# A change to a kernel

A Trainium2 kernel in raw Bass. Each change is traced through the code before it is run; then its result is given, and at the end why.

## The inputs

From the reference program:

~~~python
D_MODEL = 1024
BATCH = 1
SEQ = 256
DEPTH = 2
DEC_BATCH = 8
DEC_SEQ = 1
PAST_LEN = 1024
PAGE_SIZE = 128
HEAD_DIM = 64
D_MIX = D_MODEL
A_HEADS = 4
A_WIDTH = A_HEADS * HEAD_DIM
A_BRANCHES = ((128, 1), (512, 4), (2048, 16))
A_WIN = max(w for w, _ in A_BRANCHES)
B_HEADS = 8
B_KV_HEADS = 2
B_GROUP = B_HEADS // B_KV_HEADS
B_WIDTH = B_HEADS * HEAD_DIM
B_KV_WIDTH = B_KV_HEADS * HEAD_DIM
CMP_BLK = 32
SEL_BLK = 64
CMP_PER_SEL = SEL_BLK // CMP_BLK
N_SEL = 16
B_WIN = 512
FORCE_BONUS = 16.0
C_WIDTH = D_MIX - A_WIDTH - B_WIDTH
C_BLOCKS = 4
C_BLK = C_WIDTH // C_BLOCKS
CONV_W = 4
LRU_C = 8.0
D_FF = 2816
ALPHA = (2 * DEPTH) ** 0.25
BETA = (8 * DEPTH) ** -0.25
ROPE_THETA = 10000.0
Q_BLK = 128
EPS = 1e-5
SCALE = HEAD_DIM ** -0.5
IN_SPLITS = (A_WIDTH, A_WIDTH, A_WIDTH, B_WIDTH, B_KV_WIDTH, B_KV_WIDTH, B_KV_WIDTH, B_KV_WIDTH, B_KV_WIDTH, B_KV_WIDTH, 3 * B_HEADS, C_WIDTH, C_WIDTH)
IN_IS_VALUE = (0, 0, 1, 0, 0, 1, 0, 1, 0, 1, 0, 0, 0)
~~~

The reference program's inputs, by name, type and shape:

~~~text
x_prompt: float32 [1, 256, 1024]
x_sample: float32 [8, 1, 1024]
cache_a_kv: float32 [2, 8, 1024, 2, 4, 64]
cache_bc_kv: float32 [2, 80, 128, 2, 2, 64]
cache_bs_kv: float32 [2, 80, 128, 2, 2, 64]
cache_bw_kv: float32 [2, 8, 512, 2, 2, 64]
state_c_h: float32 [2, 8, 256]
state_c_conv: float32 [2, 8, 3, 256]
page_table: int32 [8, 8]
w_in: float32 [2, 1024, 2584]
b_gate: float32 [2, 24]
cmp_wk: float32 [2, 32, 64]
cmp_wv: float32 [2, 32, 64]
out_g_a: float32 [2, 256]
out_g_b: float32 [2, 512]
out_g_c: float32 [2, 256]
conv_w: float32 [2, 4, 256]
conv_b: float32 [2, 256]
lru_wr: float32 [2, 4, 64, 64]
lru_br: float32 [2, 256]
lru_wi: float32 [2, 4, 64, 64]
lru_bi: float32 [2, 256]
lru_lam: float32 [2, 256]
w_out: float32 [2, 1024, 1024]
ln_g: float32 [2, 3, 1024]
ln_b: float32 [2, 3, 1024]
ffn_wg: float32 [2, 2, 1024, 2816]
ffn_wu: float32 [2, 2, 1024, 2816]
ffn_wd: float32 [2, 2, 2816, 1024]
~~~

## The kernel

This version passes the check below. Parts that the changes do not touch are left out, as marked.

~~~python
from contextlib import ExitStack
import concourse.bass as bass
from concourse import mybir
P = 128
D_MODEL = 1024
SEQ = 256
DEPTH = 2
DEC = 8
PAST = 1024
PAGE = 128
PAGES = PAST // PAGE
HD = 64
D_FF = 2816
# ... lines 14 to 22 left out
TOK = SEQ + DEC
KC = D_MODEL // P
FC = D_FF // P
TT = SEQ // P
N_TOKEN_MAJOR = 2048
N_GATES = 24
C_COL = N_TOKEN_MAJOR + N_GATES
AQ, AK, AV, BQ, BC, BS, BW = 0, 256, 512, 768, 1280, 1536, 1792
SLOTS = 3
SLOT = 4096
GROUP = 256
FFN_GROUPS = D_FF // GROUP
FFN_USES = FFN_GROUPS + KC
MIX_USES = 5 + 2
LAYER_USES = 2 * FFN_USES + MIX_USES
assert LAYER_USES % SLOTS == 0
WIN_USE, WOUT_USE = FFN_USES, FFN_USES + 5
LOOPED = FFN_GROUPS // SLOTS
HALF = DEC // 2
RING = HALF
RING_W = PAGES * 256 + 4 * 256 + 2 * 512
# ... lines 44 to 53 left out
V_START = KC + DEPTH
V_LAYER = 2 + 12 + 1 + 3 + 5 + 1 + 1 + 2 * (2 * HALF + 3 + 3)
A_LAYER = 2 + 4 + 5 + 2 * (1 + 10) + 2 * 2 * HALF
# ... lines 57 to 75 left out
    def next(self, sem, by=1):
# ... lines 77 to 80 left out
def build(nc, x_prompt, x_sample, cache_a_kv, cache_bc_kv, cache_bs_kv, cache_bw_kv, state_c_h, state_c_conv,
# ... lines 82 to 87 left out
    with ctx:
# ... lines 89 to 92 left out
        def rounded(name, over, first, shape):
            return nc.alloc_sbuf_tensor_at(name, shape, F32R, offset=placed[over] + 4 * first)
        def sem(name):
            return ctx.enter_context(nc.semaphore(name))
        consts = sb("consts", [P, TABLE_COLS])
        weights = sb("weights", [P, SLOTS, SLOT])
        ring = sb("ring", [P, RING, RING_W])
# ... lines 100 to 106 left out
        gate_w = sb("gate_w", [P, KC, N_GATES])
# ... lines 108 to 114 left out
        shared = sb("shared", [P, 12560])
        at = [0]
        def carve(cols, reset=None):
# ... lines 118 to 128 left out
        feats = carve(10 * TOK).rearrange("p (c t) -> p c t", c=10)
# ... lines 130 to 165 left out
        samples = z_flat[0:DEC, 0:2048]
        def table_of(name, rows_=P):
            a, b = TABLE[name]
# ... lines 169 to 176 stand in the diff
            a = free_ring[0]
            free_ring[0] += cols
            assert free_ring[0] <= RING_W
            return ring[:, SLOTS, a:a + cols]
        carve_ring(KC * TOK)
# ... lines 182 to 188 stand in the diff
            return weights[:, k % SLOTS, half_of(k, half)]
# ... lines 190 to 196 stand in the diff
            return weights[:, k % SLOTS, :]
        def rows_of(t):
            if t < TT:
                return P, slice(t * P, (t + 1) * P), tokens[:, t, :]
            return DEC, slice(SEQ, TOK), samples
        banks = [ctx.enter_context(nc.psum_tensor(f"bank{i}", [P, 512], F32)) for i in range(8)]
        consts_in, table_in, x_in, rows_in, page_in = sem("consts_in"), sem("table_in"), sem("x_in"), sem("rows_in"), sem("page_in")
        small_in, gate_w_in, lru_w_in = sem("small_in"), sem("gate_w_in"), sem("lru_w_in")
        landed = [sem(f"landed{i}") for i in range(SLOTS)]
        ring_in = [sem(f"ring_in{i}") for i in range(RING)]
        ring_used = sem("ring_used")
        bc_in = [sem(f"bc_in{i}") for i in range(2)]
        bc_weighted, bc_used = sem("bc_weighted"), sem("bc_used")
        cleared, warm_ready, eps_ready = sem("cleared"), sem("warm_ready"), sem("eps_ready")
        v_full, v_free = sem("v_full"), sem("v_free")
        a_full, a_free = sem("a_full"), sem("a_free")
        s_full, s_free = sem("s_full"), sem("s_free")
        gate_full, up_full, silu_done, hidden_done = sem("gate_full"), sem("up_full"), sem("silu_done"), sem("hidden_done")
        y_full, z_done, sq_done, stat_done = sem("y_full"), sem("z_done"), sem("sq_done"), sem("stat_done")
        lam_ready, lam_exp, var_done, std_done, norm_done, x_ready = sem("lam_ready"), sem("lam_exp"), sem("var_done"), sem("std_done"), sem("norm_done"), sem("x_ready")
        tok_ready, gates_raw, gates_ready = sem("tok_ready"), sem("gates_raw"), sem("gates_ready")
        xc_ready, gate_r, lru_f, lru_s, gelu_ready, finals_ready = (
            sem("xc_ready"), sem("lru_gates"), sem("lru_f"), sem("lru_s"), sem("gelu_ready"), sem("finals_ready"))
        prod_ready, cmp_ready, masked, exps, probs_ready, pv_done = (
            sem("prod_ready"), sem("cmp_ready"), sem("masked"), sem("exps"), sem("probs_ready"), sem("pv_done"))
# ... lines 222 to 227 stand in the diff
        s_masked, s_exps, imp_ready, s_probs, s_pt, outs_ready, sub_done, mean_done = (
            sem("s_masked"), sem("s_exps"), sem("imp_ready"), sem("s_probs"), sem("s_pt"),
            sem("outs_ready"), sem("sub_done"), sem("mean_done"))
        rms_sq, rms_stat, rms_std, yn_ready = sem("rms_sq"), sem("rms_stat"), sem("rms_std"), sem("yn_ready")
        vec, act_own = sem("vector_step"), sem("scalar_step")
        stage_ready, rows_stored, states_stored, y_stored = (
            sem("stage_ready"), sem("rows_stored"), sem("states_stored"), sem("y_stored"))
        state_ready = sem("state_ready")
# ... lines 236 to 249 stand in the diff
            bc_count, ring_count = [0], [0]
            sp.dma_start(pt_sb[:, :], page_table.rearrange("b p -> (b p)").unsqueeze(0)).then_inc(page_in, 16)
            sp.dma_start(stage[:, 0:TT, :], x_prompt[0].rearrange("(t p) d -> p t d", p=P)).then_inc(x_in, 16)
# ... lines 253 to 272 stand in the diff
                for dst, src in parts:
                    sp.dma_start(dst, src).then_inc(landed[k % SLOTS], 16)
            def ffn_parts(l, j, k, col):
                dst = slot(k).rearrange("p (w c f) -> p w c f", w=2, c=KC)
                return [(dst[:, i, :, :], w[l, j].rearrange("(c p) f -> p c f", p=P)[:, :, col])
                        for i, w in enumerate((ffn_wg, ffn_wu))]
            def load_ring(l, b, parts=range(4)):
                s = b % RING
                for part in parts:
                    if part == 0:
                        ring_count[0] += 1
                        if ring_count[0] > RING:
                            sp.wait_ge(ring_used, ring_count[0] - RING)
                    if part < 2:
                        for p in range(part * 4, part * 4 + 4):
                            page = sp.value_load(pt_sb[0:1, b * PAGES + p:b * PAGES + p + 1], min_val=0, max_val=n_pool - 1)
                            sp.dma_start(ring[:, s, p * 256:(p + 1) * 256],
                                         cache_bs_kv[l, bass.ds(page, 1)].rearrange("o r a h d -> (o r) (a h d)"))\
                                .then_inc(ring_in[s], 16)
                    if part == 2:
                        sp.dma_start(ring[:, s, 2048:3072].rearrange("p (t n) -> p t n", t=4),
                                     cache_bw_kv[l, b].rearrange("(t p) a h d -> p t (a h d)", p=P)).then_inc(ring_in[s], 16)
                    if part == 3:
                        rows_a = cache_a_kv[l, b].rearrange("r a h d -> r (a h d)")
                        sp.dma_start(ring[:, s, 3072:3584], rows_a[PAST - P:PAST, :]).then_inc(ring_in[s], 16)
                        sp.dma_start(ring[0:96, s, 3584:4096],
                                     rows_a[512:896, :].rearrange("(p s) n -> p s n", s=4)[:, 0, :]).then_inc(ring_in[s], 16)
                        sp.dma_start(ring[96:P, s, 3584:4096],
                                     rows_a[0:512, :].rearrange("(p s) n -> p s n", s=16)[:, 0, :]).then_inc(ring_in[s], 16)
            def load_bc(l, b, part):
                n = bc_count[0]
                bc_count[0] += 1
                if n >= 2:
                    sp.wait_ge(bc_used, n - 1)
# ... lines 307 to 312 left out
            def ffn(l, j, base):
                for g in range(SLOTS):
                    load_slot(l, base + g, ffn_parts(l, j, base + g, slice(g * GROUP, (g + 1) * GROUP)))
                    if l + j + g == 0:
                        sp.dma_start(consts[:, 2 * P:], table[:, 2 * P:]).then_inc(table_in, 16)
                with sp.Fori(1, LOOPED) as i:
                    for s in range(SLOTS):
                        sp.wait_ge(up_full, (2 * l + j) * FC + 2 * (s - SLOTS + 1) + i * (2 * SLOTS))
                        for dst, src in ffn_parts(l, j, base + s, bass.ds(i * (SLOTS * GROUP) + s * GROUP, GROUP)):
                            sp.dma_start(dst, src).then_inc(landed[(base + s) % SLOTS], 16)
# ... lines 323 to 330 left out
            for l in range(DEPTH):
                ffn(l, 0, 0)
                w = w_in[l].rearrange("(c p) n -> p c n", p=P)
                def load_w_in(g):
                    col = slice((g - 1) * 512, g * 512) if g else slice(C_COL, C_COL + 512)
                    dst = slot(WIN_USE + g).rearrange("p (c n) -> p c n", c=KC)
                    load_slot(l, WIN_USE + g, [(dst[:, a:a + 4, :], w[:, a:a + 4, col]) for a in (0, 4)])
# ... lines 338 to 347 stand in the diff
                    sp.wait_ge(v_full, V_START + (l - 1) * V_LAYER + 15)
                sp.dma_start(gate_w[:, :, :], w[:, :, N_TOKEN_MAJOR:C_COL]).then_inc(gate_w_in, 16)
                load_w_in(1)
                load_w_in(2)
                load_pages(2, 5)
                load_w_in(3)
# ... lines 354 to 360 stand in the diff
                    col = slice(g * 512, (g + 1) * 512)
                    rows_b = wo[256:768, col].rearrange("(k g d) n -> k d g n", k=2, g=4)
                    load_slot(l, WOUT_USE + g, [
                        (dst[:, 0:2, :], wo[0:256, col].rearrange("(c p) n -> p c n", p=P)),
                        (dst[0:HD, 2:6, :], rows_b[0]), (dst[HD:P, 2:6, :], rows_b[1]),
                        (dst[:, 6:8, :], wo[768:1024, col].rearrange("(c p) n -> p c n", p=P))])
                for b in range(HALF, DEC):
                    load_ring(l, b)
                sp.wait_ge(mix_ready, l + 1)
                ffn(l, 1, WOUT_USE + 2)
        @block.gpsimd
        def _(pool):
# ... lines 373 to 394 left out
            for l in range(DEPTH):
# ... lines 396 to 400 left out
                pool.dma_start(gate_bias[:, l, :], b_gate[l].unsqueeze(0).to_broadcast([P, N_GATES])).then_inc(small_in, 16)
            def subtract_mean(n):
                pool.wait_ge(mean_done, n + 1)
                for c in pool_chunks(n):
                    nc.gpsimd.tensor_tensor(z[:, c, :], z[:, c, :], mean_sb[:, :], ALU.subtract).then_inc(sub_done, 1)
            for l in range(DEPTH):
# ... lines 407 to 421 left out
                for col, width, out_p, out_s in ((AK, 512, a_prompt, a_sample), (BC, 256, bc_prompt, bc_sample),
# ... lines 423 to 427 left out
                    pool.dma_start(dst, tokens[:, :, col:col + width]).then_inc(rows_stored, 16)
                    pool.dma_start(out_s[l, :, 0].rearrange("b a h d -> b (a h d)"),
                                   samples[:, col:col + width]).then_inc(rows_stored, 16)
                subtract_mean(3 * l + 1)
                subtract_mean(3 * l + 2)
            for half in range(2):
                col = slice(half * 512, (half + 1) * 512)
                pool.wait_ge(stage_ready, 3 * (half + 1))
                pool.dma_start(y_prompt[0].rearrange("(t p) d -> p t d", p=P)[:, :, col], stage[:, 0:TT, col]).then_inc(y_stored, 16)
                pool.dma_start(y_sample.rearrange("b s d -> (b s) d")[:, col], stage[0:DEC, TT, col]).then_inc(y_stored, 16)
            pool.wait_ge(rows_stored, 16 * 8 * DEPTH)
            pool.wait_ge(states_stored, 16 * 4 * DEPTH)
            pool.wait_ge(y_stored, 64)
        @block.tensor
        def _(pe):
# ... lines 443 to 458 left out
            mm = nc.tensor.matmul
# ... lines 460 to 463 left out
            for c in range(KC):
                out = bank_v()
                for t in range(3):
                    r, col, _ = rows_of(t)
                    last = nc.tensor.transpose(out[:, col], stage[0:r, t, c * P:(c + 1) * P], ident[0:r, 0:r])
                last.then_inc(v_full, 1)
            def turn_rows():
                pe.wait_ge(rows_in, 16 * 15 * DEPTH)
                for l in range(DEPTH):
                    out = bank_v()
                    nc.tensor.transpose(out[:, 0:72], rows[0:72, 2 * l, :], ident[0:72, 0:72])
                    nc.tensor.transpose(out[:, 128:192], rows[0:64, 2 * l + 1, :], ident[0:64, 0:64]).then_inc(v_full, 1)
            def wait_x(l, phase, c=KC - 1):
                pe.wait_ge(x_ready, KC * (3 * l + phase) + c + 1)
            def ffn(l, j, base):
                f = 2 * l + j
                pe.wait_ge(v_free, made.now("v tiles"))
                def group(k, done, n0):
                    for q in range(2):
                        if not isinstance(n0, int) or f or n0 + q >= 2:
                            pe.wait_ge(hidden_done, n0 + (f * FC + q - 1))
                        for i, full in ((0, gate_full), (1, up_full)):
                            if q == 0:
                                pe.wait_ge(low_done, done + (i + 1))
# ... lines 488 to 505 stand in the diff
                    pe.wait_ge(table_in, 16)
# ... lines 507 to 513 stand in the diff
                            if g == 0:
                                pe.wait_ge(hidden_ready, f * FC + c + 1)
                            last = product(out, wh[:, i, :], wl[:, i, :], hidden_high[:, c, :], hidden_low[:, c, :],
                                           c == 0, c == FC - 1)
                    return last
                residual(3 * l + 2 * j, down)
            def product(out, w_high, w_low, v_high, v_low, start, stop):
                mm(out, w_low, v_high, start=start, stop=False)
                mm(out, w_high, v_low, start=False, stop=False)
                return mm(out, w_high, v_high, start=False, stop=stop)
            def residual(n, y_chunk):
                def stats(g):
                    pe.wait_ge(sq_done, n * KC + g + 1)
                    mm(banks[6][:, 0:TOK], mean_w, z[:, g, :], start=(g == 0), stop=(g == KC - 1), skip_group_check=True)
                    mm(banks[7][:, 0:TOK], mean_w, ln_squares[:, g % 2, :], start=(g == 0), stop=(g == KC - 1),
                       skip_group_check=True).then_inc(stat_done, 1)
                for g in range(KC):
                    if g >= 2:
                        pe.wait_ge(z_done, n * KC + g - 1)
                    y_chunk(g, banks[4 + g % 2][:, 0:TOK]).then_inc(y_full, 1)
# ... lines 534 to 536 left out
            def mix(l):
                compressed = [0]
                def compress():
                    m = compressed[0]
                    compressed[0] += 1
                    b, half = m // 2, m % 2
                    pe.wait_ge(bc_weighted, l * 2 * DEC + m + 1)
                    for i in range(4):
                        page = half * 4 + i
                        row = (b % HALF) * CMP
                        last = part(banks[4][row:row + CMP, (b // HALF) * 256:(b // HALF + 1) * 256],
# ... lines 548 to 574 stand in the diff
                        pe.wait_ge(lru_w_in, 16 * 8 * (l + 1))
                        pe.wait_ge(xc_ready, l + 1)
                        for c in range(2):
                            for i in range(2):
                                out = bank_a()
                                mm(out[:, 0:TOK], lru_w[:, c * 2 + i, :], xc[:, c, :], start=True, stop=True)\
                                    .then_inc(a_full, 1)
                    if g == 2:
# ... lines 583 to 585 left out
                        nc.tensor.transpose(out[0:36, P:2 * P], finals[:, 1, :], ident).then_inc(v_full, 1)
                        compress()
                        pe.wait_ge(gate_w_in, 16 * (l + 1))
                        for t in range(3):
# ... lines 590 to 596 stand in the diff
                for n, col_t in enumerate((AQ, AQ + P, AK, AK + P, BQ, BQ + P, BQ + 2 * P, BQ + 3 * P, BS, BW)):
                    out = bank_v() if n % 2 else bank_a()
                    for t in range(3):
                        r, col, src = rows_of(t)
                        last = nc.tensor.transpose(out[:, col], src[:, col_t:col_t + P], ident[0:r, 0:r])
                    last.then_inc(v_full if n % 2 else a_full, 1)
                feats_tiles[:] = made.now(a_full), made.now("v tiles")
# ... lines 604 to 616 left out
                def project(g, out):
                    k = WOUT_USE + g // 4
                    if g % 4 == 0:
                        pe.wait_ge(landed[k % SLOTS], landed_value(l, k))
# ... lines 621 to 629 left out
            def prompt_start(l):
# ... lines 631 to 639 left out
                last.then_inc(v_full, 1)
# ... lines 641 to 644 left out
                last.then_inc(v_full, 1)
                pe.wait_ge(cmp_ready, l + 1)
            def prompt_block(l, qb, ua, ub):
# ... lines 648 to 661 left out
                    def turn(u):
# ... lines 663 to 669 left out
                        last.then_inc(a_full, 1)
# ... lines 671 to 777 left out
            def sample_values(l, hf):
# ... lines 779 to 791 left out
                nc.tensor.transpose(out[0:DEC, 2 * RA:3 * RA], own_p[0:RA, 16:24], ida).then_inc(v_full, 1)
                pe.wait_ge(s_pt, n + 1)
                out_b, out_a = bank_v(), bank_v()
                for b in range(HALF):
                    rows8, cols = slice(b * 8, b * 8 + 8), slice(b * P, (b + 1) * P)
# ... lines 797 to 814 left out
                for b in range(HALF):
                    cols = slice(b * P, (b + 1) * P)
# ... lines 817 to 820 left out
                last.then_inc(v_full, 1)
# ... lines 822 to 825 left out
            for half in range(2):
                wait_x(DEPTH, 0, half * 4 + 3)
                for t in range(3):
                    r, col, _ = rows_of(t)
# ... lines 830 to 832 left out
                    last.then_inc(v_full, 1)
        @block.scalar
        def _(act):
            made = Tally()
            go = nc.scalar.activation
            act.wait_ge(warm_ready, 1)
            def bank_a():
                n = made.next(a_full)
                act.wait_ge(a_full, n)
# ... lines 842 to 847 left out
            def split_high(k, value):
                act.wait_ge(landed[k % SLOTS], value)
                for half in range(2):
                    go(high(k, half), raw(k, half), ACT.Copy).then_inc(high_done, 1)
            def square_chunks(n, ahead):
                go(warm[:, :], warm[:, :], ACT.Sqrt)
                for g in range(KC):
                    ahead(g)
                    act.wait_ge(z_done, n * KC + g + 1)
                    if n * KC + g >= 2:
                        act.wait_ge(stat_done, n * KC + g - 1)
                    go(ln_squares[:, g % 2, :], z[:, g, :], ACT.Square).then_inc(sq_done, 1)
                norm(n)
            def norm(n):
                l, i = n // 3, n % 3
                act.wait_ge(var_done, n + 1)
                go(rstd[:, 0, :], rstd[:, 0, :], ACT.Sqrt).then_inc(std_done, 1)
                for c in range(KC):
                    act.wait_ge(norm_done, n * KC + c + 1)
# ... lines 867 to 874 stand in the diff
                f = 2 * l + j
                base = j * (WOUT_USE + 2)
                if f == 0:
                    split_high(0, landed_value(0, 0))
                def group(g, i=None):
                    k = base + g + 1
                    for q in range(2):
                        if q == 0:
                            value = landed_value(l, k)
                            act.wait_ge(landed[k % SLOTS], value if i is None else i * 32 + value)
                        go(high(k, q), raw(k, q), ACT.Copy).then_inc(high_done, 1)
                        n = f * FC + 2 * g + q
                        act.wait_ge(gate_full, n + 1 if i is None else i * (2 * SLOTS) + (n + 1))
                        if i is not None or n >= 2:
                            act.wait_ge(hidden_ready, n - 1 if i is None else i * (2 * SLOTS) + (n - 1))
                        go(silu[:, q, :], banks[2 * q][:, 0:TOK], ACT.Silu).then_inc(silu_done, 1)
                for g in range(SLOTS):
                    group(g)
                with act.Fori(1, LOOPED) as i:
                    for g in range(SLOTS):
                        group(g, i)
                for g in range(LOOPED * SLOTS, FFN_GROUPS):
                    group(g)
                if f == 0:
                    act.wait_ge(lam_ready, 1)
                    go(rstd[:, 0, 0:4], rstd[:, 0, 0:4], ACT.Exp).then_inc(lam_exp, 1)
# ... lines 901 to 913 stand in the diff
                        go(dst[:, c, :], ps[:, 0:TOK], ACT.Sigmoid,
                           bias=params[:, l, 66 + 2 * i + c:67 + 2 * i + c]).then_inc(a_free, 1)
                act.wait_ge(a_free, made.now(a_full))
                for c in range(2):
# ... lines 918 to 931 stand in the diff
                prompt_block(l, 0, 0, 10)
                prompt_block(l, 1, 0, SPLIT)
# ... lines 934 to 941 left out
                for c in range(KC):
                    if c >= 2:
                        act.wait_ge(rms_stat, l * KC + c - 1)
                    go(squares[:, c % 2, :], mixed[:, c, :], ACT.Square).then_inc(rms_sq, 1)
# ... lines 946 to 950 left out
                def ahead(g):
                    if g == 1:
                        act.wait_ge(ring_used, 2 * HALF * (l + 1))
                        split_high(WOUT_USE + 2, landed_value(l, WOUT_USE + 2))
                square_chunks(3 * l + 1, ahead)
            def prompt_block(l, qb, ua, ub):
                nk = (qb + 1) * P
                done = (2 * l + qb) * 10
                if ua == 0:
                    act.wait_ge(masked, done + (2 * l + qb) + 1)
                    go(pc[:, :], pc[:, :], ACT.Exp).then_inc(exps, 1)
# ... lines 962 to 969 left out
                def evac(u):
# ... lines 971 to 974 left out
                    go(probs_t[:, (done + u) % 2, 0:n], ps[:, 0:n], ACT.Copy).then_inc(a_free, 1)
                exp_unit(ua)
                if ua == 0:
# ... lines 978 to 980 left out
                    go(pc_t[0:HD, :], ps[0:HD, 0:P], ACT.Copy).then_inc(a_free, 1)
# ... lines 982 to 985 left out
            def sample_scores(l, hf):
# ... lines 987 to 992 left out
                for b in range(HALF):
                    for i in (1, 3):
# ... lines 995 to 998 left out
                        go(key_t[:, m % 4, :], ps[:, :], ACT.Copy).then_inc(a_free, 1)
# ... lines 1000 to 1007 left out
        def _(dve):
            made = Tally()
            ttr = nc.vector.tensor_tensor_reduce
            tt, ts, stt, copy = nc.vector.tensor_tensor, nc.vector.tensor_scalar, nc.vector.scalar_tensor_tensor, nc.vector.tensor_copy
            reduce = nc.vector.tensor_reduce
            def bank_v(full=v_full, value=None):
                n = made.next("v tiles")
                dve.wait_ge(full, made.next(v_full) if value is None else value)
# ... lines 1016 to 1029 left out
            def low_x(c):
                tt(x_low[:, c, :], x[:, c, :], x_high[:, c, :].bitcast(F32), ALU.subtract).then_inc(low_x_ready, 1)
            for c in range(KC):
                ps = bank_v()
                copy(x[:, c, :], ps[:, 0:TOK])
                free_v(copy(x_high[:, c, :], ps[:, 0:TOK]))
                if c:
                    dve.wait_ge(v_free, c)
                    low_x(c - 1)
# ... lines 1039 to 1048 stand in the diff
                for l in range(DEPTH):
                    ps = bank_v()
                    copy(params[:, l, :], ps[:, 0:72])
# ... lines 1052 to 1057 left out
                tt(e, lam, s1, ALU.min).then_inc(lam_ready, 1)
# ... lines 1059 to 1071 left out
            def residual(n, factor, ahead):
                for g in range(KC):
                    ahead(g)
                    dve.wait_ge(y_full, n * KC + g + 1)
                    stt(z[:, g, :], banks[4 + g % 2][:, 0:TOK], factor, x[:, g, :], ALU.mult, ALU.add).then_inc(z_done, 1)
                dve.wait_ge(stat_done, (n + 1) * KC)
# ... lines 1078 to 1081 left out
                step(tt(v, banks[7][:, 0:TOK], rstd[:, 1, :], ALU.subtract))
                ts(v, v, 0.0, EPS / ALPHA ** 2, ALU.max, ALU.add).then_inc(var_done, 1)
                dve.wait_ge(std_done, n + 1)
                step(nc.vector.reciprocal(v, v))
                for c in range(KC):
                    if c in pool_chunks(n):
                        dve.wait_ge(sub_done, pool_chunks_to(n, c))
# ... lines 1089 to 1110 stand in the diff
                            value = i * (2 * SLOTS) + value
                            n_th = bass.ds(i * (2 * SLOTS) + n, 1)
                        else:
                            n_th = slice(n, n + 1)
                        h, both = silu[:, q, :], silu[:, q:q + 1, :]
                        dve.wait_ge(silu_done, value)
                        dve.wait_ge(up_full, value)
                        tt(h, h, banks[2 * q + 1][:, 0:TOK], ALU.mult).then_inc(hidden_done, 1)
                        dve.wait_ge(hidden_done, value)
                        copy(hidden_high[:, n_th, :], both).then_inc(hidden_high_done, 1)
                        dve.wait_ge(hidden_high_done, value)
                        tt(hidden_low[:, n_th, :], both, hidden_high[:, n_th, :].bitcast(F32), ALU.subtract)\
                            .then_inc(hidden_ready, 1)
# ... lines 1124 to 1126 left out
                for g in range(SLOTS):
                    group(g)
                with dve.Fori(1, LOOPED) as i:
                    for g in range(SLOTS):
                        group(g, i)
                for g in range(LOOPED * SLOTS, FFN_GROUPS):
                    group(g)
                if f == 0:
# ... lines 1135 to 1143 stand in the diff
                sin = table_of("sin", r)[:, t * HD:(t + 1) * HD].unsqueeze(1)
                src = ps[0:r, col:col + heads * HD].rearrange("p (h d) -> p h d", h=heads)
                t1 = rope_t[0:r, 0, 0:heads * HD].rearrange("p (h d) -> p h d", h=heads)
                t2 = rope_t[0:r, 1, 0:heads * HD].rearrange("p (h d) -> p h d", h=heads)
                hf = HD // 2
                tt(t1, src, cos.to_broadcast([r, heads, HD]), ALU.mult)
                tt(t2[:, :, 0:hf], src[:, :, hf:HD], sin[:, :, 0:hf].to_broadcast([r, heads, hf]), ALU.mult)
                step(tt(t2[:, :, hf:HD], src[:, :, 0:hf], sin[:, :, hf:HD].to_broadcast([r, heads, hf]), ALU.mult))
                return tt(dst, t1, t2, ALU.add)
            def mix(l):
                par = params[:, l, :]
                if l == 0:
                    dve.wait_ge(small_in, 16 * 17 * DEPTH)
                    dve.wait_ge(table_in, 16)
                weighted = [0]
                def weight():
                    k = l * 2 * DEC + weighted[0]
                    weighted[0] += 1
# ... lines 1162 to 1167 stand in the diff
                    copy(conv_x[:, c, 3:259], ps[:, 0:SEQ])
                    copy(conv_s[:, c, :, 0:3], states[:, l, c * 24:c * 24 + 24].rearrange("p (b j) -> p b j", b=DEC))
                    free_v(copy(conv_s[:, c, :, 3], ps[:, SEQ:TOK]))
# ... lines 1171 to 1173 left out
                for c in range(2):
                    for j in range(4):
                        wj = par[:, 56 + 2 * j + c:57 + 2 * j + c]
                        for dst, src in ((xc[:, c, 0:SEQ], conv_x[:, c, j:j + SEQ]), (xc[:, c, SEQ:TOK], conv_s[:, c, :, j])):
                            if j == 0:
                                mark(ts(dst, src, wj, par[:, 64 + c:65 + c], ALU.mult, ALU.add))
                            else:
                                mark(stt(dst, src, wj, dst, ALU.mult, ALU.add))
                        settle()
                dve.sem_inc(xc_ready, 1)
# ... lines 1184 to 1189 stand in the diff
                        bq = tok[:, BQ:BQ + 512].rearrange("p (g k d) -> p g k d", g=4, k=2)
                        if g == 0:
                            last = rope(ps, 0, 8, heads(AQ, 8), t, r)
                        elif g == 1:
                            rope(ps, 256, 4, bq[:, :, 0, :], t, r)
                            last = copy(tok[:, AV:AV + 256], ps[0:r, 0:256])
                        elif g == 2:
# ... lines 1197 to 1234 left out
                    if g == 2:
# ... lines 1236 to 1240 left out
                        for t in range(3):
                            r, _, _ = rows_of(t)
                            ps = bank_v()
                            free_v(tt(gates[0:r, t, :], ps[0:r, 0:N_GATES], gate_bias[0:r, l, :], ALU.add))
# ... lines 1245 to 1250 stand in the diff
                prompt_start(l)
                sample_scores(l, 0)
# ... lines 1253 to 1265 left out
                    stt(mixed[:, c, :], mixed[:, c, :], par[:, 48 + c:49 + c], rstd[:, g, :], ALU.mult, ALU.mult)\
                        .then_inc(yn_ready, 1)
# ... lines 1268 to 1274 stand in the diff
                n_s[0] += 1
                dve.wait_ge(s_full, n_s[0])
                return banks[5 + (n_s[0] - 1) % 3]
            def prompt_start(l):
                settle()
                for t in range(TT):
                    mark(tt(prod_c[:, t, 0:256], tokens[:, t, BC:BC + 256], cmp_w[:, l, :], ALU.mult))
# ... lines 1282 to 1291 left out
                dve.wait_ge(a_full, l * A_LAYER + 11)
# ... lines 1293 to 1299 left out
            def prompt_block(l, qb, ua, ub):
# ... lines 1301 to 1306 left out
                    if ua == 0:
                        for k in range(2):
                            ps = bank_s()
                            stt(pc[:, :].rearrange("p (g k n) -> p g k n", g=4, k=2)[:, :, k, :],
                                ps[:, 0:32].rearrange("p (g n) -> p g n", g=4), SCALE, vis_add[:, 0:4, :],
                                ALU.mult, ALU.add).then_inc(s_free, 1)
                        dve.wait_ge(s_free, n_s[0])
                        step(reduce(mx, p3, AX_X, ALU.max))
                        tt(p3, p3, mx.unsqueeze(2).to_broadcast([P, 8, 8]), ALU.subtract).then_inc(masked, 1)
# ... lines 1316 to 1322 left out
                    def norm_unit(u):
# ... lines 1324 to 1330 left out
                        tt(pr, pr, st[:, 4:6].unsqueeze(2).to_broadcast([P, 2, nk]), ALU.mult).then_inc(probs_ready, 1)
# ... lines 1332 to 1358 left out
            def sample_scores(l, hf):
# ... lines 1360 to 1364 left out
                for k in range(2):
                    half = slice(k * HD, (k + 1) * HD)
# ... lines 1367 to 1429 left out
            def sample_values(l, hf):
# ... lines 1431 to 1465 left out
                for k in range(2):
                    half = slice(k * HD, (k + 1) * HD)
# ... lines 1468 to 1490 left out
def shape_table():
# ... lines 1492 to 1506 left out
    half = HD // 2
# ... lines 1508 to 1554 left out
~~~

## The check

Each version is built for the chip and then run in the instruction-level simulator with its race detector on. The run must end, and the outputs must be finite and agree with the reference within bounds. A version can fail by a data race, a semaphore race, a deadlock, NaN or inf, wrong values, a read of memory that it has not written, or a refusal by the build. The simulator fills memory that was never written with NaN and refuses most reads of bytes that still belong to an earlier tile. The race detector takes semaphore waits and drains, with what follows from them, as order. Queue order serves between TensorE's matmuls and transposes, except in the row-tile case below; on another engine it does not order a compute instruction's write after an earlier compute instruction's read, whatever the distance. It also counts as data races, when nothing orders them, two engines on one PSUM bank and 32-partition quadrant, reads included; two matmuls from different row tiles of one tiling mode into one bank and quadrant; and two Pool instructions in which different Q7 cores both read or both write the same 16 partitions, the cores being counted from each operand's start partition. A wait on an engine's compute instruction covers its earlier compute instructions. Most reads of SBUF or PSUM bytes last written under another tensor's name are refused, padding included.

## Change 1, to the kernel above

~~~diff
--- before.py
+++ after.py
@@ -169,8 +169,11 @@
             return consts[0:rows_, a:b]
         assert RING_W == SLOT and SLOTS < RING
         x_high = rounded("x_high", "z", 0, [P, KC, TOK])
+        mix_x_high = rounded("mix_x_high", "shared", TT * 2048 + 2 * TOK, [P, KC, TOK])
+        mix_x_high_f32 = feats[:, 2:10, :]
+        mix_x_low = rounded("mix_x_low", "x", 0, [P, KC, TOK])
         x_low = rounded("x_low", "ring", SLOTS * RING_W, [P, KC, TOK])
-        w_high = rounded("w_high", "ring", 0, [P, SLOTS, SLOT])
+        w_high = rounded("w_high", "ring", 0, [P, RING, SLOT])
         w_low = rounded("w_low", "weights", 0, [P, SLOTS, SLOT])
         free_ring = [0]
         def carve_ring(cols):
@@ -182,7 +185,7 @@
         ln_squares = carve_ring(2 * TOK).rearrange("p (c t) -> p c t", c=2)
         rows = carve_ring(2 * DEPTH * P).rearrange("p (l n) -> p l n", l=2 * DEPTH)
         def half_of(k, half):
-            down = (k % (WOUT_USE + 2)) >= FFN_GROUPS
+            down = (k % (WOUT_USE + 2)) >= FFN_GROUPS and not WIN_USE <= k < WOUT_USE
             n = (FC * P if down else SLOT) // 2
             return slice(half * n, (half + 1) * n)
         def raw(k, half):
@@ -190,7 +193,8 @@
         def low(k, half):
             return w_low[:, k % SLOTS, half_of(k, half)]
         def high(k, half):
-            return w_high[:, k % SLOTS, half_of(k, half)]
+            place = 2 + (k - WIN_USE) % 2 if WIN_USE <= k < WOUT_USE else k % SLOTS
+            return w_high[:, place, half_of(k, half)]
         ident = table_of("ident")
         mean_w = table_of("mean")
         def slot(k):
@@ -222,6 +226,7 @@
         mix_ready = sem("mix_ready")
         high_done, low_done, low_x_ready, high_x_ready = (
             sem("high_done"), sem("low_done"), sem("low_x_ready"), sem("high_x_ready"))
+        x_restored = sem("x_restored")
         hidden_high_done, hidden_ready = sem("hidden_high_done"), sem("hidden_ready")
         q_ready, cmp_full, cmp_out = sem("q_ready"), sem("cmp_full"), sem("cmp_out")
         kt_used, scores_read = sem("kt_used"), sem("scores_read")
@@ -236,14 +241,28 @@
         landed_at, landed_layer = landed_counts()
         def landed_value(l, k):
             return l * landed_layer[k % SLOTS] + landed_at[k]
-        def halves_before(l, j, u):
-            return 2 * ((2 * l + j) * FFN_USES + u)
-        def feeds_ffn(n):
-            return n % 3 != 0 and n < 3 * DEPTH - 1
+        def halves_before(l, k):
+            return 2 * (l * (LAYER_USES - 2) + (k if k < WOUT_USE else k - 2))
+        def split_x(n):
+            return n < 3 * DEPTH - 1
         def pool_chunks(n):
-            return [c for c in range(KC) if feeds_ffn(n) or c % 3]
+            return [c for c in range(KC) if split_x(n) or c % 3]
         def pool_chunks_to(n, c):
             return sum(len(pool_chunks(m)) for m in range(n)) + len([i for i in pool_chunks(n) if i <= c])
+        def used(l, k):
+            if k < 0:
+                l, k = l - 1, k + LAYER_USES
+            if k == WIN_USE:
+                return a_full, l * A_LAYER + 2
+            if k <= WIN_USE + 4 and k > WIN_USE:
+                return v_full, V_START + l * V_LAYER + (5, 8, 11, 18)[k - WIN_USE - 1]
+            if k in (WOUT_USE, WOUT_USE + 1):
+                return y_full, (3 * l + 1) * KC + 4 * (k - WOUT_USE + 1)
+            j = k > WOUT_USE
+            g = k - (WOUT_USE + 2) * j
+            if g < FFN_GROUPS:
+                return up_full, (2 * l + j) * FC + 2 * (g + 1)
+            return y_full, (3 * l + 2 * j) * KC + g - FFN_GROUPS + 1
         block = ctx.enter_context(nc.Block())
         @block.sync
         def _(sp):
@@ -253,20 +272,6 @@
             sp.dma_start(stage[0:DEC, TT, :], x_sample.rearrange("b s d -> (b s) d")).then_inc(x_in, 16)
             sp.dma_start(consts[:, 0:2 * P], table[:, 0:2 * P]).then_inc(consts_in, 16)
             sp.wait_ge(page_in, 16)
-            def used(l, k):
-                if k < 0:
-                    l, k = l - 1, k + LAYER_USES
-                if k == WIN_USE:
-                    return a_full, l * A_LAYER + 2
-                if k <= WIN_USE + 4 and k > WIN_USE:
-                    return v_full, V_START + l * V_LAYER + (5, 8, 11, 18)[k - WIN_USE - 1]
-                if k in (WOUT_USE, WOUT_USE + 1):
-                    return y_full, (3 * l + 1) * KC + 4 * (k - WOUT_USE + 1)
-                j = k > WOUT_USE
-                g = k - (WOUT_USE + 2) * j
-                if g < FFN_GROUPS:
-                    return up_full, (2 * l + j) * FC + 2 * (g + 1)
-                return y_full, (3 * l + 2 * j) * KC + g - FFN_GROUPS + 1
             def load_slot(l, k, parts):
                 if l * LAYER_USES + k >= SLOTS:
                     sp.wait_ge(*used(l, k - SLOTS))
@@ -338,10 +343,12 @@
                 def load_pages(a, b):
                     for m in range(a, b):
                         load_bc(l, m // 2, m % 2)
-                        if m >= 2:
-                            if m == 2 + 4 * SLOTS:
-                                sp.wait_ge(stat_done, (3 * l + 1) * KC)
+                        if 2 <= m < 10:
                             load_ring(l, (m - 2) // 4, [(m - 2) % 4])
+                        if m == 13:
+                            sp.wait_ge(*used(l, WIN_USE + 3))
+                        if m >= 13:
+                            load_ring(l, 3, [m - 13])
                 load_pages(0, 2)
                 load_w_in(0)
                 if l:
@@ -354,7 +361,9 @@
                 load_pages(5, 8)
                 load_w_in(4)
                 load_pages(8, 2 * DEC)
-                load_ring(l, HALF - 1, (2, 3))
+                load_ring(l, 3, [3])
+                sp.wait_ge(*used(l, WIN_USE + 4))
+                load_ring(l, 2)
                 wo = w_out[l]
                 for g in range(2):
                     dst = slot(WOUT_USE + g).rearrange("p (c n) -> p c n", c=KC)
@@ -488,18 +497,18 @@
                             wh, wl = (w(k, i).rearrange("p (c f) -> p c f", c=KC) for w in (high, low))
                             for c in range(KC):
                                 if isinstance(n0, int) and n0 + q + i == 0:
-                                    pe.wait_ge(low_x_ready, f * KC + c + 1)
+                                    pe.wait_ge(low_x_ready, (3 * l + 2 * j) * KC + c + 1)
                                 last = product(banks[2 * q + i][:, 0:TOK], wh[:, c, q * P:(q + 1) * P],
                                                wl[:, c, q * P:(q + 1) * P], x_high[:, c, :], x_low[:, c, :],
                                                c == 0, c == KC - 1)
                             last.then_inc(full, 1)
                 for g in range(SLOTS):
-                    group(base + g, halves_before(l, j, g), 2 * g)
+                    group(base + g, halves_before(l, base + g), 2 * g)
                 with pe.Fori(1, LOOPED) as i:
                     for s in range(SLOTS):
-                        group(base + s, i * (2 * SLOTS) + halves_before(l, j, s), i * (2 * SLOTS) + 2 * s)
+                        group(base + s, i * (2 * SLOTS) + halves_before(l, base + s), i * (2 * SLOTS) + 2 * s)
                 for g in range(LOOPED * SLOTS, FFN_GROUPS):
-                    group(base + g, halves_before(l, j, g), 2 * g)
+                    group(base + g, halves_before(l, base + g), 2 * g)
                 if f == 0:
                     pe.wait_ge(hidden_done, FC)
                     turn_rows()
@@ -507,7 +516,7 @@
                 def down(g, out):
                     k = base + FFN_GROUPS + g
                     for half in range(2):
-                        pe.wait_ge(low_done, halves_before(l, j, FFN_GROUPS + g) + half + 1)
+                        pe.wait_ge(low_done, halves_before(l, k) + half + 1)
                         wh, wl = (w(k, half).rearrange("p (c d) -> p c d", d=P) for w in (high, low))
                         for i in range(FC // 2):
                             c = half * (FC // 2) + i
@@ -548,27 +557,30 @@
                                     table_of("selw")[:, 28 - 4 * page:60 - 4 * page], bc_pages[:, m % 2, i, :],
                                     start=(page == 0), stop=(page == 7))
                     last.then_inc(bc_used, 1)
+                def parts_of(k, c, cols):
+                    half, i = c // 4, c % 4
+                    if i == 0:
+                        pe.wait_ge(low_done, halves_before(l, k) + half + 1)
+                    return (w(k, half).rearrange("p (c n) -> p c n", c=4)[:, i, cols] for w in (high, low))
                 k = WIN_USE
-                w = slot(k).rearrange("p (c n) -> p c n", c=KC)
-                pe.wait_ge(landed[k % SLOTS], landed_value(l, k))
                 for m in range(4):
                     out = bank_v() if m < 2 else bank_a()
                     for c in range(KC):
                         if m == 0:
-                            wait_x(l, 1, c)
-                        last = mm(out[:, 0:TOK], w[:, c, m * P:(m + 1) * P], x[:, c, :], start=(c == 0), stop=(c == KC - 1))
+                            pe.wait_ge(low_x_ready, (3 * l + 1) * KC + c + 1)
+                        last = product(out[:, 0:TOK], *parts_of(k, c, slice(m * P, (m + 1) * P)),
+                                       mix_x_high[:, c, :], mix_x_low[:, c, :], c == 0, c == KC - 1)
                     last.then_inc(v_full if m < 2 else a_full, 1)
                     if m >= 2:
                         compress()
                 for g in range(4):
                     k = WIN_USE + 1 + g
-                    w = slot(k).rearrange("p (c n) -> p c n", c=KC)
-                    pe.wait_ge(landed[k % SLOTS], landed_value(l, k))
                     for t in range(3):
                         r, col, _ = rows_of(t)
                         out = bank_v()
                         for c in range(KC):
-                            last = mm(out[0:r, :], x[:, c, col], w[:, c, :], start=(c == 0), stop=(c == KC - 1))
+                            last = product(out[0:r, :], mix_x_high[:, c, col], mix_x_low[:, c, col],
+                                           *parts_of(k, c, slice(0, 512)), c == 0, c == KC - 1)
                         last.then_inc(v_full, 1)
                         compress()
                     if g == 0:
@@ -590,7 +602,8 @@
                             r, col, _ = rows_of(t)
                             out = bank_v()
                             for c in range(KC):
-                                last = mm(out[0:r, 0:N_GATES], x[:, c, col], gate_w[:, c, :], start=(c == 0), stop=(c == KC - 1))
+                                mm(out[0:r, 0:N_GATES], mix_x_high_f32[:, c, col], gate_w[:, c, :], start=(c == 0), stop=False)
+                                last = mm(out[0:r, 0:N_GATES], x[:, c, col], gate_w[:, c, :], start=False, stop=(c == KC - 1))
                             last.then_inc(v_full, 1)
                         compress()
                 pe.wait_ge(tok_ready, 12 * (l + 1))
@@ -867,8 +880,8 @@
                     affine = dict(bias=params[:, l, 24 + i * 8 + c:25 + i * 8 + c],
                                   scale=params[:, l, i * 8 + c:i * 8 + c + 1])
                     go(x[:, c, :], z[:, c, :], ACT.Identity, **affine).then_inc(x_ready, 1)
-                    if feeds_ffn(n):
-                        go(x_high[:, c, :], z[:, c, :], ACT.Identity, **affine).then_inc(high_x_ready, 1)
+                    if split_x(n):
+                        go((x_high if i else mix_x_high)[:, c, :], z[:, c, :], ACT.Identity, **affine).then_inc(high_x_ready, 1)
                 if i != 0 and n < 3 * DEPTH - 1:
                     go(warm[:, :], warm[:, :], ACT.Silu)
             def ffn(l, j):
@@ -901,13 +914,21 @@
                 def ahead(g):
                     if g < KC - 1:
                         split_high(base + FFN_GROUPS + g + 1, landed_value(l, base + FFN_GROUPS + g + 1))
-                    elif j and l < DEPTH - 1:
+                    elif not j:
+                        split_high(WIN_USE, landed_value(l, WIN_USE))
+                    elif l < DEPTH - 1:
                         split_high(0, landed_value(l + 1, 0))
                 square_chunks(3 * l + 2 * j, ahead)
             def mix(l):
+                def split_w_in(g):
+                    if g >= 2:
+                        act.wait_ge(*used(l, WIN_USE + g - 2))
+                    split_high(WIN_USE + g, landed_value(l, WIN_USE + g))
+                split_w_in(1)
                 for c in range(2):
                     ps = bank_a()
                     go(gelu[:, c, :], ps[:, 0:TOK], ACT.Gelu_apprx_tanh).then_inc(a_free, 1)
+                split_w_in(2)
                 for c in range(2):
                     for i, dst in enumerate((lru_r, lru_i)):
                         ps = bank_a()
@@ -918,14 +939,18 @@
                     go(lru_t[:, c, :], lru_r[:, c, :], ACT.Tanh, scale=decay[:, l, c:c + 1]).then_inc(gate_r, 1)
                 for c in range(2):
                     go(rstd[:, c, :], lru_r[:, c, :], ACT.Exp, scale=decay[:, l, c:c + 1]).then_inc(gate_r, 1)
+                split_w_in(3)
                 act.wait_ge(lru_f, l + 1)
                 for c in range(2):
                     go(lru_t[:, c, :], lru_t[:, c, :], ACT.Sqrt, scale=-1.0).then_inc(lru_s, 1)
+                split_w_in(4)
                 act.wait_ge(gates_raw, l + 1)
                 for t in range(3):
                     r, _, _ = rows_of(t)
                     go(gates[0:r, t, :], gates[0:r, t, :], ACT.Sigmoid).then_inc(gates_ready, 1)
                 for n in range(0, 10, 2):
+                    if n == 2:
+                        act.wait_ge(x_restored, l + 1)
                     ps = bank_a()
                     go(feats[:, n, :], ps[:, 0:TOK], ACT.Copy).then_inc(a_free, 1)
                 sample_scores(l, 0)
@@ -1039,10 +1064,9 @@
             v_read()
             low_x(KC - 1)
             dve.sem_inc(x_ready, KC)
-            def split_low(l, j, u, halves=(0, 1), i=None):
-                k = j * (WOUT_USE + 2) + u
+            def split_low(l, k, halves=(0, 1), i=None):
                 for half in halves:
-                    value = halves_before(l, j, u) + half + 1
+                    value = halves_before(l, k) + half + 1
                     dve.wait_ge(high_done, value if i is None else i * (2 * SLOTS) + value)
                     tt(low(k, half), raw(k, half), high(k, half).bitcast(F32), ALU.subtract).then_inc(low_done, 1)
             def columns():
@@ -1089,22 +1113,25 @@
                     else:
                         step(tt(z[:, c, :], z[:, c, :], mean_sb[:, :], ALU.subtract))
                     tt(z[:, c, :], z[:, c, :], v, ALU.mult).then_inc(norm_done, 1)
-                    if feeds_ffn(n) and c >= 2:
+                    if split_x(n) and c >= 2:
                         low_of_norm(n, c - 2)
-                if feeds_ffn(n):
+                if split_x(n):
                     low_of_norm(n, KC - 2)
                     low_of_norm(n, KC - 1)
             def low_of_norm(n, c):
-                m = (2 * (n // 3) + n % 3 // 2) * KC + c + 1
-                dve.wait_ge(high_x_ready, m)
-                low_x(c)
+                dve.wait_ge(high_x_ready, n * KC + c + 1)
+                if n % 3:
+                    low_x(c)
+                else:
+                    tt(mix_x_low[:, c, :], x[:, c, :], mix_x_high_f32[:, c, :], ALU.subtract).then_inc(low_x_ready, 1)
             def ffn(l, j):
                 f = 2 * l + j
+                base = j * (WOUT_USE + 2)
                 if f == 0:
-                    split_low(0, 0, 0)
+                    split_low(0, 0)
                 def group(g, i=None):
                     for q in range(2):
-                        split_low(l, j, g + 1, (q,), i)
+                        split_low(l, base + g + 1, (q,), i)
                         n = 2 * g + q
                         value = f * FC + n + 1
                         if i is not None:
@@ -1135,9 +1162,11 @@
                     columns()
                 def ahead(g):
                     if g < KC - 1:
-                        split_low(l, j, FFN_GROUPS + g + 1)
-                    elif j and l < DEPTH - 1:
-                        split_low(l + 1, 0, 0)
+                        split_low(l, base + FFN_GROUPS + g + 1)
+                    elif not j:
+                        split_low(l, WIN_USE)
+                    elif l < DEPTH - 1:
+                        split_low(l + 1, 0)
                 residual(3 * l + 2 * j, 0.5 / ALPHA, ahead)
             def rope(ps, col, heads, dst, t, r):
                 cos = table_of("cos", r)[:, t * HD:(t + 1) * HD].unsqueeze(1)
@@ -1162,6 +1191,7 @@
                     dve.wait_ge(bc_in[k % 2], 64 * (k // 2 + 1))
                     pages = bc_pages[:, k % 2, :, :]
                     tt(pages, pages, cmp_w[:, l, :].unsqueeze(1).to_broadcast([P, 4, 256]), ALU.mult).then_inc(bc_weighted, 1)
+                split_low(l, WIN_USE + 1)
                 mark(nc.vector.memset(conv_x[:, :, 0:3], 0.0))
                 for c in range(2):
                     ps = bank_v()
@@ -1184,6 +1214,8 @@
                 for g in range(4):
                     for t in range(3):
                         r, _, tok = rows_of(t)
+                        if t and g < 3:
+                            split_low(l, WIN_USE + 2 + g, (t - 1,))
                         weight()
                         ps = bank_v()
                         heads = lambda a, n: tok[:, a:a + n * HD].rearrange("p (h d) -> p h d", h=n)
@@ -1245,6 +1277,8 @@
                         weight()
                         v_read()
                         dve.sem_inc(gates_raw, 1)
+                tt(x[:, :, :], mix_x_high_f32, x[:, :, :], ALU.add).then_inc(x_restored, 1)
+                dve.wait_ge(x_restored, l + 1)
                 for n in range(1, 10, 2):
                     ps = bank_v()
                     free_v(copy(feats[:, n, :], ps[:, 0:TOK]))
@@ -1268,7 +1302,7 @@
                 dve.wait_ge(rows_stored, 16 * 8 * (l + 1))
                 def ahead(g):
                     if g == 1:
-                        split_low(l, 1, 0)
+                        split_low(l, WOUT_USE + 2)
                 residual(3 * l + 1, 1.0 / ALPHA, ahead)
             n_s = [0]
             def bank_s():
~~~

### Trace

1. The diff, hunk by hunk. Constants: FFN_USES = 19, WIN_USE = 19, WOUT_USE = 24, LAYER_USES = 45, TOK = 264, RING = 4.
- New float32r tensors `mix_x_high` (over `shared`, element 4624) and `mix_x_low` (over `x`); view `mix_x_high_f32 = feats[:, 2:10, :]`; `w_high` grows to four ring slots.
- `half_of`: uses 19..23 get halves of 2048 columns.
- `high`: uses 19..23 go to ring slots 2, 3, 2, 3, 2.
- New semaphore `x_restored`.
- `halves_before` counts by use; `split_x` replaces `feeds_ffn`; `used` moves out of the sync block (two hunks).
- SP: ring loads in order 0, 1, 3, 2; `stat_done` wait removed; waits on `used(22)` and `used(23)` added.
- PE `ffn`: new `low_x_ready` and `low_done` values.
- PE `mix`: input projection through `product` and `parts_of`; `landed` and `wait_x` waits removed; the gate matmul is doubled.
- ACT: norm 3l writes `mix_x_high`; `split_high` for uses 19..23; wait on `x_restored`.
- DVE: `split_low` by use, `low_of_norm` for n = 3l, splits for uses 19..23, the add that restores `x`.

2. Do the half counters agree? `halves_before(0, 19)` = 38. ACT has split uses 0..18, which gives 38 increments, so use 19 yields 39 and 40. DVE waits for 39 and 40, and `parts_of` waits for the same values of `low_done`. Uses 20..23 bring the count to 48, and `halves_before(0, 26)` = 2·24 = 48. A layer holds 43 split uses, and `halves_before(1, 0)` = 86. The counts match. The removed PE `landed` waits are replaced by the chain `landed` → `high_done` → `low_done`.

3. Do the x counters agree? The prologue leaves `low_x_ready` at 8. Norm 0 adds 9..16, and PE `mix` waits `(3 * l + 1) * KC + c + 1` = 9..16. `ffn(0, 1)` waits 17..24, from norm 1; `ffn(1, 0)` waits 25..32, from norm 2; `ffn(1, 1)` waits 41..48, from norm 4. The old formula gave c + 1 for the first split norm, so `high_x_ready` starts at 0, and `n * KC + c + 1` fits norms 0..4. That wait is on the ACT instruction after the write of `x[:, c, :]`, so it also stands in for `wait_x`.

4. Is ring slot 2 free when ACT writes `high(19)` in `ahead(7)`? Its last user is use 17 (17 % 3 = 2), down chunk g = 6. At trip g = 6 ACT ran `act.wait_ge(z_done, n * KC + g + 1)` with value 7. That increment follows DVE's wait for `y_full` 7, the last matmul on use 17. This orders the overwrite. DVE's own read of `high(17)` precedes `low_done`, on which those matmuls waited.

5. Who writes the bytes that `mix_x_high_f32` reads, and under which name? Norm 0 has i = 0, so ACT runs `go((x_high if i else mix_x_high)[:, c, :], z[:, c, :], ...)`. `rounded` allocates with `nc.alloc_sbuf_tensor_at(name, ...)`, a tensor of its own named "mix_x_high", covering elements 4624..6736 of `shared`. The reading view is cut from `feats`, which comes from `carve`, defined right after `shared = sb("shared", [P, 12560])`. The body of `carve` is left out. The offset `TT * 2048 + 2 * TOK` equals 4096 token columns plus two chunks of `feats`, which is what `feats[:, 2:10, :]` skips, and both spans hold 2112 elements. So the view names the same bytes through `shared`.

6. The first read. In DVE `residual(0, ...)`, at c = 2, `low_of_norm(0, 0)` waits for `high_x_ready` 1. Since n % 3 = 0 it runs `tt(mix_x_low[:, c, :], x[:, c, :], mix_x_high_f32[:, c, :], ALU.subtract)`. The access is ordered after ACT's write, so it is no race. The bytes were last written as "mix_x_high" and are read as "shared", and the check refuses most reads of bytes last written under another tensor's name. The other splits read through the writer's own name: `x_high[:, c, :].bitcast(F32)`, `high(k, half).bitcast(F32)`, `hidden_high[...].bitcast(F32)`. This line does not. It executes on every schedule in layer 0.

7. The same pattern recurs later. `mix_x_low[:, c, :]` overwrites `x` under a new name. The gate matmuls then read `mix_x_high_f32[:, c, col]` and `x[:, c, col]`, and the restoring add reads both again. Each is a cross-name read, and each comes after the read of step 6.

8. Can the ACT write of `high(20)` into ring slot 3 fail earlier? It covers `x_low`, `ln_squares` and `rows`. `split_w_in(1)` follows ACT's waits up to `norm_done` 8. On DVE the fourth `norm_done` increment stands after `low_of_norm(0, 0)`, and the PSUM page of the Trainium skill gives VectorE's queue as strict FIFO, so step 6 is reached first. PE's reads of slot 3 precede `stat_done` 8, which DVE awaited before `var_done`, which ACT awaited. `split_w_in(2..4)` wait on `used` of uses 19, 20 and 21, the previous tenants of slots 2, 3 and 2.

9. The ring loads. Slots 0 and 1 load from m = 2, after `load_w_in(2)` has waited `used(18)`, that is `y_full` 8, the end of the down matmuls. Slot 3 loads after `used(22)`, `v_full` at V_START + 11, the last tile of g = 2. That PE increment comes after the statistics matmuls, so it covers the removed `stat_done` wait. Slot 2 loads after `used(23)`. For a cycle: the wait at m = 13 needs PE tiles that depend on bc loads up to about m = 10, all issued earlier, and `used(23)` comes after all 16 bc loads. No cycle shows. The lines that raise `ring_used` and `lru_f` are left out.

10. The restore. The add overwrites `x` after DVE has taken the g = 3 banks, so PE's reads of `mix_x_low` are complete. ACT writes `feats[:, 0, :]` outside the span and waits for `x_restored` before chunk 2. DVE waits on it before its own chunks. These waits order the writes over `mix_x_high`.

11. Operand legality. All three matmuls of `product` take float32r on both sides, outputs are 264 or 512 columns in one bank, and `start` is set only on the first matmul of each group. The gate pair is float32 on both sides. On a float32r stationary operand of 8 columns, as in the sample rows, the Trainium skill does not say. No new space is taken, because the new tensors overlay existing ones and `w_high` ends at 4·4096 elements, the size of `ring`.

12. Weighing. Counters, slot reuse and ring order close on printed lines, and no printed line points to a refusal by the build. The cross-name read of step 6 is certain on every schedule and is the first fault met, at the first layer norm; those of step 7 lie behind it. What else `shared` holds at 4624..6736 during norm 0 is left out. The forecast is a refused read of bytes last written under another tensor's name.

Verdict before the run: it reads memory that it has not written, or goes out of bounds (chance of passing: 9 in 100).

### Result

The version read memory that it had not written, or went out of bounds.

~~~text
RuntimeError: Attempt to read data for sbuf tensor shared (id: 24) accessed memory that's potentially conflicting with
  - mix_x_high_52 (line 94, 
~~~

## Trying a fix

Step 6 found this: the refused tensor `shared` is `mix_x_high_f32`, and `mix_x_high_52` is ACT's name for its bytes; the message is cut after line 94. Step 7's reads of `x` over `mix_x_low` repeat the slip. Both views must come from the writers' own tensors.

~~~diff
--- before.py
+++ after.py
@@ -171,6 +171,7 @@
         x_high = rounded("x_high", "z", 0, [P, KC, TOK])
         mix_x_high = rounded("mix_x_high", "shared", TT * 2048 + 2 * TOK, [P, KC, TOK])
-        mix_x_high_f32 = feats[:, 2:10, :]
+        mix_x_high_f32 = mix_x_high[:, :, :].bitcast(F32)
         mix_x_low = rounded("mix_x_low", "x", 0, [P, KC, TOK])
+        mix_x_low_f32 = mix_x_low[:, :, :].bitcast(F32)
         x_low = rounded("x_low", "ring", SLOTS * RING_W, [P, KC, TOK])
         w_high = rounded("w_high", "ring", 0, [P, RING, SLOT])
@@ -604,5 +605,5 @@
                             for c in range(KC):
                                 mm(out[0:r, 0:N_GATES], mix_x_high_f32[:, c, col], gate_w[:, c, :], start=(c == 0), stop=False)
-                                last = mm(out[0:r, 0:N_GATES], x[:, c, col], gate_w[:, c, :], start=False, stop=(c == KC - 1))
+                                last = mm(out[0:r, 0:N_GATES], mix_x_low_f32[:, c, col], gate_w[:, c, :], start=False, stop=(c == KC - 1))
                             last.then_inc(v_full, 1)
                         compress()
@@ -1278,5 +1279,5 @@
                         v_read()
                         dve.sem_inc(gates_raw, 1)
-                tt(x[:, :, :], mix_x_high_f32, x[:, :, :], ALU.add).then_inc(x_restored, 1)
+                tt(x[:, :, :], mix_x_high_f32, mix_x_low_f32, ALU.add).then_inc(x_restored, 1)
                 dve.wait_ge(x_restored, l + 1)
                 for n in range(1, 10, 2):
~~~

The subtract, the gate matmuls and the restoring add now read both halves under the names that wrote them, and the add rewrites `x` under its own name before later readers. Addresses, counts and space stay as they were. The remaining risk is a fault hidden so far: another tenant of `shared` at 4624..6736 during the projection, or a `lru_f` increment that DVE reaches only after its split of use 23. Both rest on left-out lines; a pass is likelier than not. Chance of passing: 70 in 100.

The patched version passed the check.

The run confirms the cross-name read as the refused one; the patched version was not run on a chip. If `feats` lies where step 5 places it, which rests on left-out lines, the patch reads the same bytes after the same waits under the writers' names, so the program does the same as before and only the name check is quiet. It gives up no overlap and no part of the change. The two `mix_x_low_f32` reads were not tested alone. Neither fault the forecast feared on left-out lines showed.

## Why change 1 failed

The deciding rule comes from the check's description: most reads of bytes last written under another tensor's name are refused, whatever waits order them. Before the change, `low_x` met the rule because it reads `x_high[:, c, :].bitcast(F32)`, the writer's own name.

The wait on `high_x_ready` already orders the read after the write, so likely only the checker objects and a chip would read the intended bytes (not run).

The trace in hindsight. Steps 5 and 6 decided it, and both hold.

Step 5 rested on the left-out body of `carve`. The message shows a read through `shared` conflicting with `mix_x_high`, and the patched version, whose only removed reads of `shared` are those of the view, ties that read to the view. Step 3 inferred the start value of `high_x_ready`, and step 9 rested on unprinted increments of `ring_used` and `lru_f`.

Step 7's reads of `x` after the write through `mix_x_low` are absent from the patched version, which reads `mix_x_low_f32` instead; that failure itself was not run. The patched version keeps the counters, ring order and 8-column float32r operand, which settles steps 2 to 4 and 8 to 11 for the build and simulator only.

To carry over. When a change overlays a new named tensor on existing SBUF bytes, check that every read goes through the name that last wrote the bytes, with a bitcast for another dtype; most reads through a view of the tensor underneath are refused until the bytes have been rewritten through that tensor.
